# A change to a kernel

A Trainium2 kernel in raw Bass. Each change is traced through the code before it is run; then its result is given, and at the end why.

## The inputs

From the reference program:

~~~python
D_MODEL = 1024
BATCH = 1
SEQ = 1024
DEPTH = 2
DEC_BATCH = 1
DEC_SEQ = 64
PAST_LEN = 2048
CHUNK = 64
N_EVEN = (DEPTH + 1) // 2
N_ODD = DEPTH // 2
EPS = 1e-6
A_HEADS = 16
A_KV_HEADS = 4
A_HEAD_DIM = 64
A_GROUP = A_HEADS // A_KV_HEADS
A_WIDTH = A_HEADS * A_HEAD_DIM
WINDOW = 128
WIN_CHUNKS = -(-WINDOW // CHUNK)
WIN_ROWS = WIN_CHUNKS * CHUNK
B_HEADS = 4
B_DK = 128
B_DV = 256
B_WIDTH = B_HEADS * B_DV
B_LOWRANK = 16
B_GATE_NORM = 16.0
C_WIDTH = 1536
C_BLOCKS = 8
C_BLOCK = C_WIDTH // C_BLOCKS
CONV_W = 4
LRU_C = 8.0
MIX_EVEN = A_WIDTH + B_WIDTH
SPLIT_EVEN = (A_WIDTH, A_KV_HEADS * A_HEAD_DIM, A_KV_HEADS * A_HEAD_DIM,
              B_HEADS * B_DK, B_HEADS * B_DK, B_WIDTH, B_LOWRANK, MIX_EVEN)
IN_EVEN = sum(SPLIT_EVEN)
IN_ODD = 2 * C_WIDTH
kernel_name = "hybrid_swa_gla_rglru_stream_step"
~~~

## The kernel

This version passes the check below. Parts that the changes do not touch are left out, as marked.

~~~python
from contextlib import ExitStack
import numpy as np
import concourse.bass as bass
from concourse import mybir
F32 = mybir.dt.float32
F32R = mybir.dt.float32r
ALU = mybir.AluOpType
ACT = mybir.ActivationFunctionType
AX = mybir.AxisListType
P = 128
DM = 1024
SEQ, DEC = 1024, 64
LIVE = SEQ + DEC
NCH = 3
CW = 364
TOK = NCH * CW
KD = DM // P
EPS = 1e-6
CHUNK = 64
NCK = LIVE // CHUNK
A_HEADS, A_KV, A_DIM = 16, 4, 64
WIN = 128
# ... lines 23 to 27 left out
MIX = 16
OFF_Q, OFF_K, OFF_V, OFF_BQ, OFF_BK, OFF_BV, OFF_LR, OFF_G = 0, 1024, 1280, 1536, 2048, 2560, 3584, 3600
PIECE = 1024
PC_LR, PC_K, PC_V = 0, 1, 3
PC_A, A_PCS = 5, 4
PC_B0 = PC_A + A_KV * A_PCS
# ... lines 34 to 39 left out
USE_A = (2, 1)
USE_A1 = (USE_A[0] + 2, USE_A[1] + 2)
USE_B0 = USE_A1[0] + 4 * (A_KV - 1)
USE_B = (USE_B0 + 3, USE_A1[1])
# ... lines 44 to 49 left out
VC_SINK = 30
VC_C = 46
VB = 12
VC_ALL = VC_C + KC * VB
CC_ID, CC_CAUSAL, CC_DIST = 0, 128, 256
# ... lines 55 to 70 stand in the diff
    return 3 + 3 * m + n
def tile_rows(t):
    return DEC if t == NT - 1 else P
def build_program(nc, xT, weights, vecs_d, consts_d, wlr_d, kc_d, vc_d, sg_d,
                  yT, k_out, v_out, gla_p_out, gla_s_out, conv_out, lru_out):
    k_all = nc.dram_tensor("k_scratch", (A_KV, A_DIM, SEQ + WIN + DEC), F32).ap()
    x1_d = nc.dram_tensor("x1_scratch", (KD, P, TOK), F32).ap()
    ctx = ExitStack()
    with ctx:
        at_byte = [32 * -(-nc.sbuf_base // 32)]
        def sb(name, shape, dt=F32, at=None):
            size = 4 * int(np.prod(shape[1:]))
            if at is None:
                at = at_byte[0]
                at_byte[0] += 32 * -(-size // 32)
            return nc.alloc_sbuf_tensor_at(name, shape, dt, offset=at)
        def sem(name):
            return ctx.enter_context(nc.semaphore(name))
        H = sb("H", [P, MIX, TOK], F32R)
        y_at = at_byte[0]
        Y = sb("Y", [P, MIX, TOK])
        Yr = sb("Yr", [P, MIX, TOK], F32R, at=y_at)
        raw = sb("raw", [P, 2, PIECE])
        w_hi = sb("w_hi", [P, 2, PIECE], F32R)
        w_lo = sb("w_lo", [P, 2, PIECE], F32R)
        vecs = sb("vecs", [P, VC_ALL])
        consts = sb("consts", [P, CC_ALL])
# ... lines 98 to 106 stand in the diff
        cur_n = sb("cur_n", [P, 3, 4])
        lamt = sb("lamt", [P, KC])
        cvo = sb("cvo", [P, KC, 2 * EXT])
        lro = sb("lro", [P, KC, 2])
        arena_at = at_byte[0]
        arena = sb("arena", [P, ARENA])
        ur = sb("ur", [P, 2, 3, TOK], F32R, at=arena_at)
        def part(at, *shape):
            n = int(np.prod(shape))
            assert at + n <= ARENA
            v = arena[:, at:at + n]
            if len(shape) == 2:
                return v.rearrange("p (a b) -> p a b", a=shape[0])
            if len(shape) == 3:
                return v.rearrange("p (a b c) -> p a b c", a=shape[0], b=shape[1])
            return v
        X = part(0, KD, TOK)
        sq = part(KD * TOK, TOK)
        res = part(9 * TOK, 2, TOK)
        acc = part(ARENA - 2 * TOK, TOK)
        rb = part(ARENA - TOK, TOK)
        diag = part(9 * TOK, NT, P)
# ... lines 129 to 143 stand in the diff
        kg = part(3 * TOK, TOK)
        kd = part(4 * TOK, TOK)
        sq2 = part(2 * TOK, 2, TOK)
        gs = part(5 * TOK, 2, TOK)
        tb = part(7 * TOK, 2, TOK)
        Vb = part(7 * TOK, NT, 256)
        o0 = 7 * TOK + NT * 256
        kdT = part(o0, 2, P)
        aT = part(o0 + 512, 2, P)
        St = part(o0 + 768, 3, 256)
        Sst = part(o0 + 1536, 256)
        qs, ks = gs[:, 0, :], gs[:, 1, :]
        elast = part(o0 + 1792, NCK)
        qf = part(o0 + 1792 + NCK, NCK)
        kf = part(o0 + 1792 + 2 * NCK, NCK)
        etile = part(o0 + 1792 + 3 * NCK, NT)
        assert o0 + 1792 + 3 * NCK + NT <= ARENA - 2 * TOK
        xc = part(6 * TOK, 1104)
        tr, ti, aa, th, sa = (part(6 * TOK + 1104 + n * TOK, TOK) for n in range(5))
        gc = th
        U = Y[:, 12:15, :]
        cgz = Y[:, 15, :]
        ps = ctx.enter_context(nc.psum_tensor("ps", [P, 8, 512], F32))
        sets = [ps[:, 0:3, :], ps[:, 3:6, :]]
        def chunks(ap):
# ... lines 169 to 181 stand in the diff
        ones_set, w_hi_done, w_split = sem("ones_set"), sem("w_hi_done"), sem("w_split")
        half_done, piece_done = sem("half_done"), sem("piece_done")
        drained = [sem("drained0"), sem("drained1")]
        acc_zero, sq_done, acc_done, ssq_done = sem("acc_zero"), sem("sq_done"), sem("acc_done"), sem("ssq_done")
        ms_done, std_done, rt_done, diag_done = sem("ms_done"), sem("std_done"), sem("rt_done"), sem("diag_done")
# ... lines 187 to 197 stand in the diff
            "bias_ready", "lora_done", "z_act", "z_sub", "gc_done"))
        q_ready, k0_ready, q0_ready, ks_done, e_done, kd_done, s0_ready, b_gate = (sem(n) for n in (
            "q_ready", "k0_ready", "q0_ready", "ks_done", "e_done", "kd_done", "s0_ready", "b_gate"))
        el_done, y_zeroed = sem("el_done"), sem("y_zeroed")
        at_done, kdt_done, at_masked, kdT_done = (sem(n) for n in (
            "at_done", "kdt_done", "at_masked", "kdT_done"))
        tf_set, f_done = sem("tf_set"), sem("f_done")
        gds_done, s_upd, go_done, go_saved = sem("gds_done"), sem("s_upd"), sem("go_done"), sem("go_saved")
        sq2_done, sq2_added, gn_done, gn_std, gn_rstd, gs_done, bn_done, b_done = (sem(n) for n in (
            "sq2_done", "sq2_added", "gn_done", "gn_std", "gn_rstd", "gs_done", "bn_done", "b_done"))
        y_hi_done, y_lo_done = sem("y_hi_done"), sem("y_lo_done")
        lam_act, nsp_ready, cur_ready, xc_zeroed = (sem(n) for n in (
            "lam_act", "nsp_ready", "cur_ready", "xc_zeroed"))
        cv_step, cv_done, u_hi_done, u_lo_done, cvo_done = (sem(n) for n in (
            "cv_step", "cv_done", "u_hi_done", "u_lo_done", "cvo_done"))
        c_tanh, c_a, c_w, c_sqrt, c_iu, c_b, c_scan, c_gy, c_y = (sem(n) for n in (
# ... lines 214 to 216 left out
        def _(sp):
# ... lines 218 to 225 left out
        def _(pool):
# ... lines 227 to 247 left out
        def _(pe):
            def project(s, kts, piece, rhs_hi, rhs_lo, st, first=True, last=True, at0=0, ready=None, half_end=3):
                for n, k in enumerate(kts):
# ... lines 251 to 255 left out
                    for m, (lw, rx) in enumerate(((w_hi, rhs_hi), (w_lo, rhs_hi), (w_hi, rhs_lo))):
                        for c in range(NCH):
                            mm = pe.matmul(sets[st][:, c, 0:CW], lw[:, s, w], rx[:, k, c * CW:(c + 1) * CW],
# ... lines 259 to 263 left out
            H_hi, H_lo = H[:, 0:KD, :], H[:, KD:2 * KD, :]
# ... lines 265 to 268 left out
            def sum_squares(n):
                pe.wait_ge(acc_done, KD * (n + 1))
                for t in range(NT):
                    m = TOK - SEQ if t == NT - 1 else P
                    mm = pe.matmul(ps[0:m, 7, t:t + 1], acc[:, t * P:t * P + m], ones[:, 0:1], start=True, stop=True)
                mm.then_inc(ssq_done, 1)
            def broadcast(n, bank):
# ... lines 276 to 279 left out
                mm = pe.matmul(ps[:, bank, CW:CW + TOK - SEQ], ones, diag[:, NT - 1, 0:TOK - SEQ],
                               start=True, stop=True)
                mm.then_inc(bc_done, 1)
            def project_v(piece, base, between=None):
                for t in range(NT):
# ... lines 285 to 289 left out
                    for k in K8:
                        if t == 0 and k % 2 == 0:
                            pe.wait_ge(w_split, 2 * piece + (k // 2 + 1))
                        wk = slice((k % 4) * 256, (k % 4) * 256 + 256)
                        s = 1 - k // 4
                        for n, (lx, rw) in enumerate(((H_hi, w_hi), (H_hi, w_lo), (H_lo, w_hi))):
                            mm = pe.matmul(ps[0:m, 6 + t % 2, 0:256], lx[:, k, t * P:t * P + m], rw[:, s, wk],
                                           start=(k == 0 and n == 0), stop=(k == KD - 1 and n == 2))
                        if t == NT - 1 and k % 2:
# ... lines 299 to 306 stand in the diff
                             ready=(h_lo_done, 0))
                if k == KD - 1:
                    mm.then_inc(piece_done, 1)
            for k in range(3):
                low_rank_input(k)
            for k in K8:
                if k + 3 < KD:
                    low_rank_input(k + 3)
                b = project(1, [k], PC_K, H_hi, H_lo, 1, first=(k == 0), last=(k == KD - 1), at0=k)
            b.then_inc(piece_done, 1)
            pe.wait_ge(drained[0], 1)
            for k in K8:
# ... lines 319 to 322 left out
                a = project(0, [k], PC_K + 1, H_hi, H_lo, 0, first=(k == 0), last=(k == KD - 1), at0=k)
            a.then_inc(piece_done, 1)
            pe.wait_ge(rb_done, 1)
            project_v(PC_V, 0)
            for n in range(A_PCS):
# ... lines 328 to 367 stand in the diff
                pe.wait_ge(drained[0], before)
                for c in range(NCH):
# ... lines 370 to 413 stand in the diff
                project_v(piece, NT * (i + 1), None if last else lambda: low_rank(i + 1, u0))
                pe.wait_ge(q_ready, i + 1)
                if not last:
                    pe.wait_ge(drained[0], u0 + 1)
                pe.wait_ge(v_free, NT * (i + 2))
                T0 = NT * i
                def front(t):
                    r = tile_rows(t)
# ... lines 422 to 424 left out
                    cols = slice(t * P, t * P + r)
                    mm = pe.matmul(ps[0:r, t % 2, 0:r], kg[:, cols], qg[:, cols], start=True, stop=True)
                    if r == P:
                        mm = pe.matmul(ps[0:CHUNK, t % 2, CHUNK:P], kd[:, t * P:t * P + CHUNK],
                                       qg[:, t * P + CHUNK:(t + 1) * P], start=True, stop=True)
                    mm.then_inc(at_done, 1)
                    pe.transpose(ps[0:r, 2 + 3 * (t % 2), 0:P], ks[:, cols], ident).then_inc(kdt_done, 1)
                def back(t):
# ... lines 433 to 445 left out
                    for e in range(2):
# ... lines 447 to 452 left out
                        mm = pe.matmul(ps[:, 3 + t % 2, e * P:e * P + r], state, qs[:, t * P:t * P + r],
# ... lines 454 to 468 left out
                for c in range(NCH):
                    mm = pe.matmul(sets[1][:, c, 0:CW], ones, sq2[:, 0, c * CW:(c + 1) * CW], start=True, stop=True)
# ... lines 471 to 501 left out
            def out_tile(s, kt, half, k, piece, ready):
                row = half * kt + k
                mm = project(1 - s, [row], piece, H, Yr, s, first=(row == 0), last=(row == 2 * kt - 1), at0=k,
# ... lines 505 to 509 left out
            def odd_group(i, p, first=False):
# ... lines 511 to 513 left out
                for n in range(3):
                    if first and n < 2:
                        for k in K8:
# ... lines 517 to 520 left out
                            mm = project(1 - n, [k], piece + n, H_hi, H_lo, n, first=(k == 0), last=(k == KD - 1),
# ... lines 522 to 526 left out
                for m in range(3):
                    kts = ((0, 1), (0, 1, 2), (1, 2))[m]
                    for n in range(2):
# ... lines 530 to 533 left out
                        project((p + 2 * m) % 2, kts, piece + 3 + 2 * m, U_hi, U_lo, v % 2, at0=4 * n,
                                half_end=None).then_inc(piece_done if n else half_done, 1)
# ... lines 536 to 541 left out
            with pe.Fori(1, 2) as i:
# ... lines 543 to 548 left out
        def _(act):
            act.wait_ge(ones_set, 1)
            act.activation(lamt[:, 0:1], ones[:, 0:1], ACT.Square)
            act.dma_start(vecs[:, :], vecs_d).then_inc(vecs_in, 16)
# ... lines 553 to 559 stand in the diff
            def norm_roots(n):
                act.wait_ge(ms_done, n + 1)
                act.activation(rT[:, 0:NT - 1], rT[:, 0:NT - 1], ACT.Sqrt)
                act.activation(rT[0:TOK - SEQ, NT - 1:NT], rT[0:TOK - SEQ, NT - 1:NT], ACT.Sqrt).then_inc(std_done, 1)
            def norm_copy(n, bank):
                act.wait_ge(bc_done, n + 1)
                act.activation(rb[:, 0:SEQ].rearrange("p (a n) -> p a n", a=2), ps[:, 6:8, :], ACT.Copy)
                act.activation(rb[:, SEQ:TOK], ps[:, bank, CW:CW + TOK - SEQ], ACT.Copy).then_inc(rb_done, 1)
            act.wait_ge(vecs_in, 16)
            for b in range(KD):
                act.wait_ge(x_in[b], 16)
                split_h(0, b)
                if b:
                    act.wait_ge(acc_done, b)
                act.activation(sq, X[:, b, :], ACT.Square).then_inc(sq_done, 1)
            act.dma_start(k_all[:, :, SEQ:SEQ + WIN], kc_d).then_inc(k_all_in, 16)
            act.dma_start(V[:, 8, :], vc_d).then_inc(vcache_in, 16)
            act.wait_ge(piece_done, PC_LR + 1)
            act.activation(chunks(blr_raw), setv(0), ACT.Copy).then_inc(drained[0], 1)
            norm_roots(0)
            norm_copy(0, 5)
            for b in range(2):
                act.wait_ge(drained[1 - b], b + 1)
                for dst, c0, c1, d0, done in ((k_all, 0, SEQ, 0, k_all_in), (k_all, SEQ, LIVE, SEQ + WIN, k_all_in),
                                              (k_out, SEQ - WIN, LIVE, 0, k_saved)):
                    act.dma_start(dst[2 * b:2 * b + 2, :, d0:d0 + c1 - c0].rearrange("g d n -> (g d) n"),
# ... lines 586 to 595 stand in the diff
                if t < NT - 1:
                    act.wait_ge(v_done, t + 1)
                else:
                    act.wait_ge(piece_done, PC_V + 2)
                act.activation(V[0:r, t if t < 8 else 9, :], ps[0:r, 6 + t % 2, 0:256], ACT.Copy,
                               scale=rT[0:r, t:t + 1]).then_inc(v_free, 1)
            act.wait_ge(v_free, NT)
            act.dma_start(v_out[0:P, :], V[:, 7, :]).then_inc(v_saved, 16)
            act.dma_start(v_out[P:P + DEC, :], V[0:DEC, 9, :]).then_inc(v_saved, 16)
            def gate_tanh_of(st, use):
                act.wait_ge(drained[st], use)
                act.activation(gt, gz, ACT.Tanh, scale=0.5).then_inc(gate_tanh, 1)
            for n in range(2):
                gate_tanh_of(n, USE_A[n] + 1)
            def gate_bias(h):
                act.activation(cur_b[:, 0:1], vecs[:, bass.ds(VC_BLR + h, 1)], ACT.Copy).then_inc(bias_ready, 1)
            def log_gate(h, steps=range(3)):
                if 0 in steps:
                    act.wait_ge(lora_done, h + 1)
                    act.dma_start(wlr_cur[:, :], one(wlr_d, h + 1)).then_inc(wlr_in, 16)
                    act.activation(chunks(E), setv(0), ACT.Abs, bias=cur_b[:, 0:1]).then_inc(z_act, 1)
                if 1 in steps:
                    act.wait_ge(z_act, 3 * h + 1)
                    act.activation(E, E, ACT.Exp, scale=-1.0).then_inc(z_act, 1)
                if 2 in steps:
                    act.wait_ge(z_act, 3 * h + 2)
# ... lines 622 to 666 stand in the diff
                act.wait_ge(gc_done, h + 1)
# ... lines 668 to 675 stand in the diff
                if t < NT - 1:
                    act.wait_ge(v_done, (NT - 1) * (i + 1) + t + 1)
                else:
                    act.wait_ge(piece_done, PC_B + B_PCS * i + 2)
                act.activation(Vb[0:r, t, :], ps[0:r, 6 + t % 2, 0:256], ACT.Copy, scale=rT[0:r, t:t + 1])\
# ... lines 681 to 684 left out
            def head(i, last):
                piece = PC_B + B_PCS * i
                act.dma_start(Sst, one(sg_d, i)).then_inc(gstate_in, 16)
# ... lines 688 to 820 left out
            for b in range(KD):
                act.wait_ge(xn_done, b + 1)
                act.dma_start(yT[b], X[:, b, :]).then_inc(y_saved, 16)
            act.wait_ge(y_saved, 16 * KD)
            act.wait_ge(small_saved, 32)
            act.wait_ge(gla_saved, 32 * B_HEADS)
            act.wait_ge(k_saved, 32)
# ... lines 828 to 835 stand in the diff
                dve.wait_ge(h_hi_done, KD * n + b + 1)
                dve.scalar_tensor_tensor(H[:, KD + b, :], X[:, b, :], vecs[:, VC_N[n] + b:VC_N[n] + b + 1],
                                         H[:, b, :].bitcast(F32), ALU.mult, ALU.subtract).then_inc(h_lo_done, 1)
            def norm_factors(n):
                dve.wait_ge(ssq_done, n + 1)
                parts = [(slice(0, P), slice(0, NT - 1)), (slice(0, TOK - SEQ), slice(NT - 1, NT))]
                for r, c in parts:
                    mm = dve.tensor_scalar(rT[r, c], ps[r, 7, c], 1.0 / DM, EPS, ALU.mult, ALU.add)
                mm.then_inc(ms_done, 1)
                dve.wait_ge(std_done, n + 1)
                for r, c in parts:
                    mm = dve.reciprocal(rT[r, c], rT[r, c])
                mm.then_inc(rt_done, 1)
                dve.wait_ge(rt_done, n + 1)
                dve.tensor_tensor(diag, ident.rearrange("p (a n) -> p a n", a=1).to_broadcast([P, NT, P]),
                                  rT[:, :].rearrange("p (a n) -> p a n", n=1).to_broadcast([P, NT, P]),
# ... lines 852 to 856 left out
            for b in range(KD):
                split_h(0, b)
                if b:
                    dve.wait_ge(acc_done, b)
                dve.wait_ge(sq_done, b + 1)
                dve.tensor_tensor(acc, acc, sq, ALU.add).then_inc(acc_done, 1)
# ... lines 863 to 874 stand in the diff
            dve.tensor_tensor(chunks(kT[:, 0, :]), setv(1), chunks(rb), ALU.mult).then_inc(drained[1], 1)
            dve.wait_ge(piece_done, PC_K + 2)
            dve.tensor_tensor(chunks(kT[:, 1, :]), setv(0), chunks(rb), ALU.mult).then_inc(drained[0], 1)
            dve.tensor_tensor(blrT, blr_raw, rb, ALU.mult).then_inc(blr_ready, 1)
            def gate_in(st, piece, before):
                dve.wait_ge(piece_done, piece + 1)
                if before is not None:
                    dve.wait_ge(gated, before)
                dve.tensor_tensor(chunks(gz), setv(st), chunks(rb), ALU.mult).then_inc(drained[st], 1)
# ... lines 884 to 974 stand in the diff
            dve.memset(kf, 1.0).then_inc(tf_set, 1)
            dve.wait_ge(tf_set, 2)
            def log_gate(h, use):
                dve.wait_ge(z_act, 3 * h + 1)
                dve.tensor_scalar(chunks(Ei), setv(0), cur_b[:, 0:1], 0.0, ALU.add, ALU.min).then_inc(drained[0], 1)
                dve.wait_ge(z_act, 3 * h + 3)
                dve.wait_ge(drained[0], use)
                dve.tensor_tensor(Ei, Ei, E, ALU.subtract).then_inc(z_sub, 1)
                dve.wait_ge(z_sub, h + 1)
                for c in range(0, TOK, CHUNK):
                    e = min(c + CHUNK, TOK)
                    last = dve.tensor_tensor_scan(E[:, c:e], ones[:, 0:e - c], Ei[:, c:e], 0.0, ALU.mult, ALU.add)
                last.then_inc(gc_done, 1)
# ... lines 988 to 1019 left out
            def head(i, last):
# ... lines 1021 to 1058 left out
                def gate_in(n):
                    dve.wait_ge(piece_done, piece + 3 + n)
                    dve.tensor_tensor(chunks(gs[:, n, :]), setv(1 - n), chunks(rb), ALU.mult)\
                       .then_inc(drained[1 - n], 1)
                def gate(n):
                    dve.wait_ge(b_gate, 2 * i + n + 1)
                    dve.scalar_tensor_tensor(gs[:, n, :], tb[:, n, :], 1.0, gs[:, n, :], ALU.add, ALU.mult)\
                       .then_inc(gs_done, 1)
# ... lines 1067 to 1073 left out
                def scale():
# ... lines 1075 to 1174 left out
            def group(g, last):
# ... lines 1176 to 1182 left out
                for n in range(3):
                    st = n % 2
# ... lines 1185 to 1268 left out
        kt = w.shape[0] // P
# ... lines 1270 to 1313 left out
    vecs = np.zeros((P, VC_ALL), dt)
# ... lines 1315 to 1326 left out
    consts = np.zeros((P, CC_ALL), np.float32)
# ... lines 1328 to 1363 left out
~~~

## The check

Each version is built for the chip and then run in the instruction-level simulator with its race detector on. The run must end, and the outputs must be finite and agree with the reference within bounds. A version can fail by a data race, a semaphore race, a deadlock, NaN or inf, wrong values, a read of memory that it has not written, or a refusal by the build. The simulator fills memory that was never written with NaN and refuses most reads of bytes that still belong to an earlier tile.

## Change 1, to the kernel above

~~~diff
--- before.py
+++ after.py
@@ -55,16 +55,14 @@
 CC_SLOPE = CC_DIST + 2 * P
 CC_ALL = CC_SLOPE + A_HEADS
 NT = 9
-ATT_UNITS = 2 * NT
-K0_STEPS = 8
-LR_STEP = 2 * K0_STEPS + 1
+UNITS = 4 * NT
+HEADS = 4
+SLOTS = 2 * NT
 ARENA = 14400
 def one(t, k):
     return t[bass.ds(k, 1)].rearrange("a p n -> p (a n)")
 def slot(t, k, a=0, b=None):
     return t[:, bass.ds(k, 1), a:t.shape[2] if b is None else b].rearrange("p a n -> p (a n)")
-def unit(u):
-    return u % NT, u // NT
 def key_cols(t):
     return (P, 2 * P) if t == 0 else (0, WIN + DEC) if t == NT - 1 else (0, 2 * P)
 def c_use(m, n):
@@ -98,9 +96,8 @@
         ones = sb("ones", [P, P])[:, :]
         wlr_cur = sb("wlr_cur", [P, P])
         rT = sb("rT", [P, NT])
-        sm = sb("sm", [P, 3, 12])
+        sm = sb("sm", [P, 3, 5, HEADS])
         nsink = sb("nsink", [P, A_HEADS])
-        cur_sink = sb("cur_sink", [P, 3, 4])
         cur_b = sb("cur_b", [P, 4])
         cur = sb("cur", [P, 3, VB])
         nsp = sb("nsp", [P, KC, 4])
@@ -129,15 +126,16 @@
         blr_raw = part(9 * TOK + NT * P, TOK)
         blrT = part(ARENA - 2 * TOK, TOK)
         KW = SEQ + WIN + DEC
-        q = part(0, 2, TOK)
+        q_at = part(0, 2, TOK)
         kz = part(2184, 2, KW)
-        Vz = part(4616, 10, 192)
-        Ssb = part(6536, 3, 2, 256)
-        PT = part(8072, 2, 512)
+        Ssb = part(4616, 3, HEADS, 2 * P)
+        PT = part(7688, 2, 2, 4 * P)
+        bt = part(9736, 2, HEADS, 2 * P)
         V = Y[:, 8:11, :].rearrange("p a n -> p (a n)")[:, 0:2560].rearrange("p (a n) -> p a n", a=10)
         gt = Y[:, 12, :]
         gz = Y[:, 13, :]
         kT = Y[:, 14:16, :]
+        q_of = [kT, q_at, kT, q_at]
         E = part(0, TOK)
         Ei = part(TOK, TOK)
         qg = part(2 * TOK, TOK)
@@ -169,13 +167,15 @@
             return ap.rearrange("p (c n) -> p c n", c=NCH)
         def setv(s):
             return sets[s][:, :, 0:CW]
+        def by_head(ap):
+            return ap.rearrange("p (h n) -> p h n", n=P)
         ident = consts[:, CC_ID:CC_ID + P]
         causal = consts[:, CC_CAUSAL:CC_CAUSAL + P]
         dist = consts[:, CC_DIST:CC_DIST + 2 * P]
         w_in = [sem("w_in0"), sem("w_in1")]
         x_in = [sem(f"x_in{b}") for b in range(KD)]
         vecs_in, consts_in, wlr_in, vcache_in = sem("vecs_in"), sem("consts_in"), sem("wlr_in"), sem("vcache_in")
-        k_all_in, kz_in, gstate_in = sem("k_all_in"), sem("kz_in"), sem("gstate_in")
+        k_all_in, kz_in, gstate_in = sem("k_all_in"), [sem("kz_in0"), sem("kz_in1")], sem("gstate_in")
         res_in = [sem("res_in0"), sem("res_in1")]
         x1_saved, k_saved, v_saved, gla_saved = sem("x1_saved"), sem("k_saved"), sem("v_saved"), sem("gla_saved")
         small_saved, y_saved = sem("small_saved"), sem("y_saved")
@@ -187,11 +187,10 @@
         bc_done, rb_done, rt_init, xn_done = sem("bc_done"), sem("rb_done"), sem("rt_init"), sem("xn_done")
         h_hi_done, h_lo_done = sem("h_hi_done"), sem("h_lo_done")
         v_done, v_free = sem("v_done"), sem("v_free")
-        a_zeroed, vz_ready, gate_tanh = sem("a_zeroed"), sem("vz_ready"), sem("gate_tanh")
+        bt_ready, gate_tanh = sem("bt_ready"), sem("gate_tanh")
         gated, blr_ready, es_done = sem("gated"), sem("blr_ready"), sem("es_done")
-        sink_neg, sink_cur = sem("sink_neg"), sem("sink_cur")
-        s_done, s_free, mx_done, nm_done, ds_done = (sem(n) for n in (
-            "s_done", "s_free", "mx_done", "nm_done", "ds_done"))
+        sink_neg = sem("sink_neg")
+        s_done, nm_done, ds_done = (sem(n) for n in ("s_done", "nm_done", "ds_done"))
         exp_done, den_done, rcp_done, p_done = sem("exp_done"), sem("den_done"), sem("rcp_done"), sem("p_done")
         pt_done, pt_free, o_done, o_free = sem("pt_done"), sem("pt_free"), sem("o_done"), sem("o_free")
         bias_ready, lora_done, z_act, z_sub, gc_done = (sem(n) for n in (
@@ -299,8 +298,6 @@
                             mm.then_inc((half_done, piece_done)[k // 2 % 2], 1)
                     if t < NT - 1:
                         mm.then_inc(v_done, 1)
-            pe.sem_inc(pt_done, 3)
-            pe.sem_inc(o_done, 2)
             pe.wait_ge(ones_set, 1)
             def low_rank_input(k):
                 mm = project(0, [k], PC_LR, H_hi, H_lo, 0, first=(k == 0), last=(k == KD - 1), at0=k,
@@ -328,40 +325,54 @@
                 in_block(1 - n % 2, n % 2, PC_A + n, USE_A[n % 2] + n // 2)
             pe.wait_ge(v_free, NT)
             pe.wait_ge(drained[1], USE_A1[1])
-            pe.wait_ge(a_zeroed, 3)
-            def scores(u, U):
-                t, b = unit(u)
+            def scores(U):
+                g, t = divmod(U, NT)
                 r = tile_rows(t)
-                pe.wait_ge(s_free, U + 1)
+                if t == 0:
+                    pe.wait_ge(drained[0], USE_A1[0] + 4 * g)
+                    pe.wait_ge(kz_in[g % 2], 32 * (g // 2) + 32)
+                if U:
+                    pe.wait_ge(nm_done, HEADS * U)
                 k0, k1, c0 = (SEQ, KW, 0) if t == NT - 1 else ((t - 1) * P, (t + 1) * P, 0)
                 if t == 0:
                     k0, c0 = 0, P
-                pe.matmul(ps[0:r, 3 + u % 2, :].rearrange("p (j n) -> p j n", j=2)[:, :, c0:c0 + k1 - k0],
-                          q[:, b, t * P:t * P + r], kz[:, :, k0:k1], start=True, stop=True).then_inc(s_done, 1)
+                for b in range(2):
+                    for j in range(2):
+                        rows = slice(64 * j, 64 * j + 64)
+                        mm = pe.matmul(ps[0:r, 3 + j, 2 * P * b + c0:2 * P * b + c0 + k1 - k0],
+                                       q_of[g][rows, b, t * P:t * P + r], kz[rows, g % 2, k0:k1],
+                                       start=True, stop=True)
+                mm.then_inc(s_done, 1)
             def key_tiles(t):
                 if t == NT - 1:
                     return [(0, 8, P), (1, 9, DEC)]
                 return ([(0, t - 1, P)] if t else []) + [(1, t, P)]
-            def transposes(u, U):
-                t, _ = unit(u)
-                pe.wait_ge(pt_free, U + 1)
+            def transposes(U):
+                t = U % NT
+                r = tile_rows(t)
+                if U:
+                    pe.wait_ge(pt_free, U)
                 pe.wait_ge(p_done, U + 1)
                 for kt, _, rows in key_tiles(t):
                     for j in range(2):
-                        mm = pe.transpose(ps[0:rows, 5 + u % 2, (2 * kt + j) * P:(2 * kt + j + 1) * P],
-                                          Ssb[:, u % 3, j, kt * P:kt * P + rows], ident)
+                        for b in range(2):
+                            at = (2 * j + b) * P
+                            mm = pe.transpose(ps[0:rows, 5 + kt, at:at + r],
+                                              Ssb[0:r, U % 3, 2 * b + j, kt * P:kt * P + rows], ident[0:r, 0:r])
                 mm.then_inc(pt_done, 1)
-            def mix_values(u, U):
-                t, _ = unit(u)
+            def mix_values(U):
+                g, t = divmod(U, NT)
                 r = tile_rows(t)
-                pe.wait_ge(pt_free, U + 3)
-                pe.wait_ge(o_free, U + 1)
+                pe.wait_ge(pt_free, U + 1)
+                if U:
+                    pe.wait_ge(o_free, U)
                 tiles = key_tiles(t)
                 for n, (kt, tile, rows) in enumerate(tiles):
                     for j in range(2):
-                        mm = pe.matmul(ps[:, 7, 0:r], Vz[0:rows, tile, 64 * (1 - j):64 * (1 - j) + P],
-                                       PT[0:rows, u % 2, (2 * kt + j) * P:(2 * kt + j) * P + r],
-                                       start=(n == 0 and j == 0), stop=(n == len(tiles) - 1 and j == 1))
+                        mm = pe.matmul(by_head(ps[64 * j:64 * j + 64, 7, 0:2 * P])[:, :, 0:r],
+                                       V[0:rows, tile, A_DIM * g:A_DIM * (g + 1)],
+                                       by_head(PT[0:rows, U % 2, kt, 2 * P * j:2 * P * (j + 1)])[:, :, 0:r],
+                                       start=(n == 0), stop=(n == len(tiles) - 1))
                 mm.then_inc(o_done, 1)
             def low_rank(h, before):
                 pe.wait_ge(wlr_in, 16 * h + 16)
@@ -370,44 +381,42 @@
                     mm = pe.matmul(sets[0][:, c, 0:CW], wlr_cur[:, :], blrT[:, c * CW:(c + 1) * CW],
                                    start=True, stop=True)
                 mm.then_inc(lora_done, 1)
-            def attend(g, blocks, steps):
-                pe.wait_ge(drained[0], USE_A1[0] + 4 * g)
-                pe.wait_ge(kz_in, 32 * g + 32)
-                pe.wait_ge(vz_ready, g + 1)
-                U = ATT_UNITS * g
-                tiles = -(-3 * KD // steps)
-                for s in range(ATT_UNITS + 3):
-                    if s < ATT_UNITS:
-                        scores(s, U + s)
-                    if 0 <= s - 2 < ATT_UNITS:
-                        transposes(s - 2, U + (s - 2))
-                    if s >= 3:
-                        mix_values(s - 3, U + (s - 3))
-                    if s < blocks * steps:
-                        n, f = s // steps, s % steps
-                        piece = PC_A + A_PCS * (g + 1) + n
-                        if f == 0:
-                            pe.wait_ge(drained[0], USE_A1[0] + 4 * g + n)
-                        for x in range(tiles * f, min(tiles * (f + 1), 3 * KD)):
-                            k, m = x // 3, x % 3
-                            if k % 4 == 0 and m == 0:
-                                pe.wait_ge(w_split, 2 * piece + (k // 4 + 1))
-                            lw, rx = ((w_hi, H_hi), (w_lo, H_hi), (w_hi, H_lo))[m]
-                            for c in range(NCH):
-                                mm = pe.matmul(sets[0][:, c, 0:CW], lw[:, 1 - n % 2, k * P:(k + 1) * P],
-                                               rx[:, k, c * CW:(c + 1) * CW], start=(x == 0), stop=(x == 3 * KD - 1))
-                            if (k, m) == (3, 2):
-                                mm.then_inc(half_done, 1)
-                        if f == steps - 1:
-                            mm.then_inc(piece_done, 1)
-                    if blocks == 2 and s == LR_STEP:
-                        pe.wait_ge(blr_ready, 1)
-                        low_rank(0, USE_B0 + 2)
-            with pe.Fori(0, A_KV - 1) as g:
-                attend(g, A_PCS, 5)
-            attend(A_KV - 1, 2, K0_STEPS)
-            pe.wait_ge(pt_free, A_KV * ATT_UNITS + 2)
-            pe.wait_ge(o_free, A_KV * ATT_UNITS + 1)
+            def fill(g, slot):
+                per = 6 if g < A_KV - 1 else 3
+                n, f = divmod(slot, 24 // per)
+                if n == (4 if g < A_KV - 1 else 2):
+                    return
+                piece = PC_A + A_PCS * (g + 1) + n
+                if f == 0:
+                    pe.wait_ge(drained[0], USE_A1[0] + 4 * g + n)
+                for x in range(per * f, per * (f + 1)):
+                    k, m = x // 3, x % 3
+                    if k % 4 == 0 and m == 0:
+                        pe.wait_ge(w_split, 2 * piece + (k // 4 + 1))
+                    lw, rx = ((w_hi, H_hi), (w_lo, H_hi), (w_hi, H_lo))[m]
+                    for c in range(NCH):
+                        mm = pe.matmul(sets[0][:, c, 0:CW], lw[:, 1 - n % 2, k * P:(k + 1) * P],
+                                       rx[:, k, c * CW:(c + 1) * CW], start=(x == 0), stop=(x == 3 * KD - 1))
+                    if (k, m) == (3, 2):
+                        mm.then_inc(half_done, 1)
+                if per * (f + 1) == 3 * KD:
+                    mm.then_inc(piece_done, 1)
+            for u in range(UNITS):
+                g, t = divmod(u, NT)
+                scores(u)
+                if u >= 2:
+                    mix_values(u - 2)
+                fill(g, 2 * t)
+                if u >= 1:
+                    transposes(u - 1)
+                fill(g, 2 * t + 1)
+            transposes(UNITS - 1)
+            mix_values(UNITS - 2)
+            pe.wait_ge(blr_ready, 1)
+            low_rank(0, USE_B0 + 2)
+            mix_values(UNITS - 1)
+            pe.wait_ge(pt_free, UNITS)
+            pe.wait_ge(o_free, UNITS)
             def gla_head(i, last):
                 u0, u1 = USE_B[0] + 3 * i, USE_B[1] + 3 * i
                 piece = PC_B + B_PCS * i
@@ -553,7 +562,6 @@
             for b in range(1, KD):
                 act.dma_start(X[:, b, :], xT[b]).then_inc(x_in[b], 16)
             act.dma_start(consts[:, :], consts_d).then_inc(consts_in, 16)
-            act.sem_inc(pt_free, 2)
             def split_h(n, b):
                 act.activation(H[:, b, :], X[:, b, :], ACT.Copy, scale=vecs[:, VC_N[n] + b:VC_N[n] + b + 1])\
                    .then_inc(h_hi_done, 1)
@@ -586,10 +594,17 @@
                                   kT[:, b, c0:c1]).then_inc(done, 16)
             def load_keys(g):
                 for j in range(2):
-                    act.dma_start(kz[64 * j:64 * j + 64, j, :], one(k_all, g)).then_inc(kz_in, 16)
+                    act.dma_start(kz[64 * j:64 * j + 64, g % 2, :], k_all[g]).then_inc(kz_in[g % 2], 16)
+            def bias_table(g):
+                for h in range(HEADS):
+                    col = CC_SLOPE + HEADS * g + h
+                    last = act.activation(bt[:, g % 2, h, :], dist, ACT.Copy, scale=consts[:, col:col + 1])
+                last.then_inc(bt_ready, 1)
             act.wait_ge(k_all_in, 80)
-            act.wait_ge(a_zeroed, 3)
+            act.wait_ge(h_lo_done, KD)
+            act.wait_ge(acc_done, KD)
             load_keys(0)
+            load_keys(1)
             act.wait_ge(rt_done, 1)
             for t in range(NT):
                 r = tile_rows(t)
@@ -622,45 +637,43 @@
                     act.activation(E, E, ACT.Ln, bias=1.0).then_inc(z_act, 1)
             act.dma_start(wlr_cur[:, :], wlr_d[0]).then_inc(wlr_in, 16)
             act.activation(cur_b[:, 0:1], vecs[:, VC_BLR:VC_BLR + 1], ACT.Copy).then_inc(bias_ready, 1)
-            def attend(g, more):
-                U = ATT_UNITS * g
-                for s in range(ATT_UNITS + 3):
-                    if s < ATT_UNITS:
-                        t, r3 = unit(s)[0], s % 3
-                        r = tile_rows(t)
-                        c0, c1 = key_cols(t)
-                        act.wait_ge(ds_done, U + s + 1)
-                        for j in range(2):
-                            act.activation(Ssb[0:r, r3, j, c0:c1], Ssb[0:r, r3, j, c0:c1], ACT.Exp,
-                                           bias=sm[0:r, r3, 2 + j:3 + j], scale=float(A_DIM) ** -0.5,
-                                           accum_out=sm[0:r, r3, 6 + j:7 + j])
-                        act.activation(sm[0:r, r3, 8:10], sm[0:r, r3, 4:6], ACT.Exp).then_inc(exp_done, 1)
-                    if not more and s > LR_STEP:
-                        log_gate(0, [s - LR_STEP - 1])
-                    if more and s in (5, 10):
-                        gate_tanh_of(0, USE_A1[0] + 4 * g + s // 5)
-                    if more and s == ATT_UNITS - 1:
-                        load_keys(g + 1)
-                    if 2 <= s < ATT_UNITS + 2:
-                        u = s - 2
-                        t, _ = unit(u)
-                        r = tile_rows(t)
-                        act.wait_ge(pt_done, U + u + 4)
-                        act.wait_ge(o_done, U + u + 1)
-                        if t == NT - 1:
-                            for kt, rows in ((0, P), (1, DEC)):
-                                last = act.activation(
-                                    PT[0:rows, u % 2, 2 * kt * P:2 * (kt + 1) * P].rearrange(
-                                        "p (j n) -> p j n", j=2)[:, :, 0:r],
-                                    ps[0:rows, 5 + u % 2, 2 * kt * P:2 * (kt + 1) * P].rearrange(
-                                        "p (j n) -> p j n", j=2)[:, :, 0:r], ACT.Copy)
-                        else:
-                            c = 2 * P if t == 0 else 0
-                            last = act.activation(PT[:, u % 2, c:512], ps[:, 5 + u % 2, c:512], ACT.Copy)
-                        last.then_inc(pt_free, 1)
-            with act.Fori(0, A_KV - 1) as g:
-                attend(g, True)
-            attend(A_KV - 1, False)
+            def exponents(U):
+                t, r3 = U % NT, U % 3
+                r = tile_rows(t)
+                c0, c1 = key_cols(t)
+                for h in range(HEADS):
+                    act.wait_ge(nm_done, HEADS * U + h + 1)
+                    act.activation(Ssb[0:r, r3, h, c0:c1], Ssb[0:r, r3, h, c0:c1], ACT.Exp,
+                                   bias=sm[0:r, r3, 0, h:h + 1], scale=-1.0, accum_out=sm[0:r, r3, 2, h:h + 1])
+                act.wait_ge(ds_done, U + 1)
+                act.activation(sm[0:r, r3, 3, :], sm[0:r, r3, 1, :], ACT.Exp).then_inc(exp_done, 1)
+            def copy_pt(U):
+                t = U % NT
+                r = tile_rows(t)
+                act.wait_ge(pt_done, U + 1)
+                if U >= 2:
+                    act.wait_ge(o_done, U - 1)
+                for kt in range(1 if t == 0 else 0, 2):
+                    rows = DEC if (kt, t) == (1, NT - 1) else P
+                    last = act.activation(by_head(PT[0:rows, U % 2, kt, :])[:, :, 0:r],
+                                          by_head(ps[0:rows, 5 + kt, :])[:, :, 0:r], ACT.Copy)
+                last.then_inc(pt_free, 1)
+            act.wait_ge(blr_ready, 1)
+            bias_table(0)
+            for u in range(UNITS):
+                g, t = divmod(u, NT)
+                more = g < A_KV - 1
+                if more and t in (2, 4):
+                    gate_tanh_of(0, USE_A1[0] + 4 * g + t // 2)
+                exponents(u)
+                if t == 3 and more:
+                    bias_table(g + 1)
+                if t == 1 and 0 < g < A_KV - 1:
+                    load_keys(g + 1)
+                if u >= 1:
+                    copy_pt(u - 1)
+            copy_pt(UNITS - 1)
+            log_gate(0)
             act.wait_ge(v_saved, 32)
             act.wait_ge(k_saved, 32)
             def decays(h):
@@ -668,8 +681,7 @@
                 act.activation(Ei, E, ACT.Exp, scale=-1.0 / GATE_NORM).then_inc(e_done, 1)
                 act.wait_ge(e_done, 2 * h + 1)
                 act.activation(E, E, ACT.Exp, scale=1.0 / GATE_NORM).then_inc(e_done, 1)
-            act.wait_ge(vz_ready, A_KV)
-            act.wait_ge(o_free, A_KV * ATT_UNITS + 1)
+            act.wait_ge(o_free, UNITS)
             act.wait_ge(y_zeroed, 1)
             def values(i, t):
                 r = tile_rows(t)
@@ -828,8 +840,6 @@
             act.wait_ge(v_saved, 32)
         @block.vector
         def _(dve):
-            dve.sem_inc(s_free, 2)
-            dve.sem_inc(o_free, 1)
             dve.memset(acc, 0.0).then_inc(acc_zero, 1)
             dve.memset(rT[:, :], 1.0).then_inc(rt_init, 1)
             def split_h(n, b):
@@ -863,12 +873,8 @@
             dve.wait_ge(consts_in, 16)
             norm_factors(0)
             dve.wait_ge(h_lo_done, KD)
-            dve.memset(kz[64:P, 0, :], 0.0).then_inc(a_zeroed, 1)
-            dve.memset(kz[0:64, 1, :], 0.0).then_inc(a_zeroed, 1)
-            dve.memset(Vz[:, :, :], 0.0).then_inc(a_zeroed, 1)
             dve.tensor_scalar(nsink[:, :], vecs[:, VC_SINK:VC_SINK + A_HEADS], -1.0, None, ALU.mult)\
                .then_inc(sink_neg, 1)
-            dve.wait_ge(a_zeroed, 3)
             dve.wait_ge(sink_neg, 1)
             dve.wait_ge(rb_done, 1)
             dve.wait_ge(piece_done, PC_K + 1)
@@ -884,91 +890,83 @@
             def gate(k):
                 dve.wait_ge(gate_tanh, k + 1)
                 dve.scalar_tensor_tensor(slot(Y, k), gt, 1.0, gz, ALU.add, ALU.mult).then_inc(gated, 1)
-            def q_in(b, st, piece):
+            def q_in(g, b, st, piece):
                 dve.wait_ge(piece_done, piece + 1)
-                dve.tensor_tensor(chunks(q[:, b, :]), setv(st), chunks(rb), ALU.mult).then_inc(drained[st], 1)
-            def attend(g, more):
-                U = ATT_UNITS * g
-                dve.wait_ge(gated, 2 * g + 2)
-                dve.tensor_copy(Vz[:, 0:9, 64:128], V[:, 0:9, bass.ds(A_DIM * g, A_DIM)])
-                dve.tensor_copy(Vz[0:64, 9, 64:128], V[0:64, 9, bass.ds(A_DIM * g, A_DIM)]).then_inc(vz_ready, 1)
-                dve.tensor_copy(cur_sink[:, 0, :], vecs[:, bass.ds(VC_SINK + 4 * g, 4)])
-                dve.tensor_copy(cur_sink[:, 2, :], consts[:, bass.ds(CC_SLOPE + 4 * g, 4)])
-                dve.tensor_copy(cur_sink[:, 1, :], nsink[:, bass.ds(4 * g, 4)]).then_inc(sink_cur, 1)
-                dve.wait_ge(sink_cur, g + 1)
-                for s in range(ATT_UNITS + 4):
-                    if s >= 4:
-                        u = s - 4
-                        t, b = unit(u)
-                        r = tile_rows(t)
-                        dve.wait_ge(o_done, U + u + 3)
-                        y = slot(Y, 2 * g + b, t * P, t * P + r)
-                        dve.tensor_tensor(y, ps[:, 7, 0:r], y, ALU.mult).then_inc(o_free, 1)
-                    if not more and s in (K0_STEPS, 2 * K0_STEPS):
-                        n = s // K0_STEPS - 1
-                        if n == 0:
-                            dve.wait_ge(k_saved, 32)
-                        dve.wait_ge(piece_done, PC_B0 + n + 1)
-                        dve.tensor_tensor(chunks(kT[:, n, :]), setv(0), chunks(rb), ALU.mult)\
-                           .then_inc(drained[0], 1)
-                    if more and s and s % 5 == 0:
-                        piece = PC_A + A_PCS * (g + 1) + (s // 5 - 1)
-                        if s < 15:
-                            gate_in(0, piece, 2 * g + (s // 5 + 1))
-                        else:
-                            q_in(s // 5 - 3, 0, piece)
-                    if s < ATT_UNITS:
-                        (t, b), r3 = unit(s), s % 3
-                        r = tile_rows(t)
-                        c0, c1 = key_cols(t)
-                        dve.wait_ge(s_done, U + s + 1)
-                        dve.wait_ge(pt_done, U + s + 1)
-                        for j in range(2):
-                            last = dve.scalar_tensor_tensor(
-                                Ssb[0:r, r3, j, c0:c1], dist[0:r, c0:c1], cur_sink[0:r, 2, 2 * b + j:2 * b + j + 1],
-                                ps[0:r, 3 + s % 2, j * 256 + c0:j * 256 + c1], ALU.mult, ALU.add)
-                        last.then_inc(s_free, 1)
-                        dve.wait_ge(s_free, U + s + 3)
-                        dve.tensor_reduce(sm[0:r, r3, 0:2], Ssb[0:r, r3, :, c0:c1], AX.X, ALU.max).then_inc(mx_done, 1)
-                        dve.wait_ge(mx_done, U + s + 1)
-                        dve.scalar_tensor_tensor(sm[0:r, r3, 2:4], sm[0:r, r3, 0:2], -float(A_DIM) ** -0.5,
-                                                 cur_sink[0:r, 1, 2 * b:2 * b + 2], ALU.mult, ALU.min)\
-                           .then_inc(nm_done, 1)
-                        dve.wait_ge(nm_done, U + s + 1)
-                        dve.tensor_tensor(sm[0:r, r3, 4:6], sm[0:r, r3, 2:4], cur_sink[0:r, 0, 2 * b:2 * b + 2],
-                                          ALU.add).then_inc(ds_done, 1)
-                    if 0 <= s - 1 < ATT_UNITS:
-                        u = s - 1
-                        t, r3 = unit(u)[0], u % 3
-                        r = tile_rows(t)
-                        c0, c1 = key_cols(t)
-                        dve.wait_ge(exp_done, U + u + 1)
-                        dve.tensor_tensor(sm[0:r, r3, 8:10], sm[0:r, r3, 8:10], sm[0:r, r3, 6:8], ALU.add)\
-                           .then_inc(den_done, 1)
-                        dve.wait_ge(den_done, U + u + 1)
-                        dve.reciprocal(sm[0:r, r3, 10:12], sm[0:r, r3, 8:10]).then_inc(rcp_done, 1)
-                        dve.wait_ge(rcp_done, U + u + 1)
-                        for j in range(2):
-                            last = dve.tensor_scalar(Ssb[0:r, r3, j, c0:c1], Ssb[0:r, r3, j, c0:c1],
-                                                     sm[0:r, r3, 10 + j:11 + j], 0.5, ALU.mult, ALU.mult)
-                        last.then_inc(p_done, 1)
-                    if more and s in (6, 11):
-                        gate(2 * g + (s // 5 + 1))
+                dve.tensor_tensor(chunks(q_of[g][:, b, :]), setv(st), chunks(rb), ALU.mult).then_inc(drained[st], 1)
+            def logits(U):
+                g, t = divmod(U, NT)
+                r3, r = U % 3, tile_rows(t)
+                c0, c1 = key_cols(t)
+                if t == 0:
+                    dve.wait_ge(bt_ready, g + 1)
+                dve.wait_ge(s_done, U + 1)
+                if U >= 3:
+                    dve.wait_ge(pt_done, U - 2)
+                for h in range(HEADS):
+                    b, j = h // 2, h % 2
+                    col = HEADS * g + h
+                    dve.tensor_tensor_reduce(Ssb[0:r, r3, h, c0:c1], ps[0:r, 3 + j, 2 * P * b + c0:2 * P * b + c1],
+                                             bt[0:r, g % 2, h, c0:c1], -float(A_DIM) ** -0.5, nsink[0:r, col:col + 1],
+                                             ALU.add, ALU.min, accum_out=sm[0:r, r3, 0, h:h + 1]).then_inc(nm_done, 1)
+                dve.wait_ge(nm_done, HEADS * U + HEADS)
+                dve.tensor_tensor(sm[0:r, r3, 1, :], sm[0:r, r3, 0, :],
+                                  vecs[0:r, VC_SINK + HEADS * g:VC_SINK + HEADS * (g + 1)], ALU.add)\
+                   .then_inc(ds_done, 1)
+            def normalize(U):
+                t, r3 = U % NT, U % 3
+                r = tile_rows(t)
+                c0, c1 = key_cols(t)
+                dve.wait_ge(exp_done, U + 1)
+                dve.tensor_tensor(sm[0:r, r3, 3, :], sm[0:r, r3, 3, :], sm[0:r, r3, 2, :], ALU.add)\
+                   .then_inc(den_done, 1)
+                dve.wait_ge(den_done, U + 1)
+                dve.reciprocal(sm[0:r, r3, 4, :], sm[0:r, r3, 3, :]).then_inc(rcp_done, 1)
+                dve.wait_ge(rcp_done, U + 1)
+                w = c1 - c0
+                dve.tensor_tensor(Ssb[0:r, r3, :, c0:c1], Ssb[0:r, r3, :, c0:c1],
+                                  sm[0:r, r3, 4, :].rearrange("p (h n) -> p h n", n=1).to_broadcast([r, HEADS, w]),
+                                  ALU.mult).then_inc(p_done, 1)
+            def attended(U):
+                g, t = divmod(U, NT)
+                r = tile_rows(t)
+                dve.wait_ge(o_done, U + 1)
+                y = Y[:, 2 * g:2 * g + 2, t * P:t * P + r]
+                dve.scalar_tensor_tensor(y, by_head(ps[:, 7, 0:2 * P])[:, :, 0:r], 0.5, y, ALU.mult, ALU.mult)\
+                   .then_inc(o_free, 1)
             for n in range(2):
                 gate_in(n, PC_A + n, n or None)
                 gate(n)
+            dve.wait_ge(k_saved, 32)
+            dve.wait_ge(k_all_in, 80)
             for n in range(2):
-                q_in(n, n, PC_A + 2 + n)
+                q_in(0, n, n, PC_A + 2 + n)
             dve.wait_ge(v_free, NT)
             dve.wait_ge(vcache_in, 16)
-            for st in range(2):
-                dve.wait_ge(drained[st], USE_A1[st])
-            with dve.Fori(0, A_KV - 1) as g:
-                attend(g, True)
-            attend(A_KV - 1, False)
+            dve.wait_ge(gated, 2)
+            for u in range(UNITS):
+                g, t = divmod(u, NT)
+                piece = PC_A + A_PCS * (g + 1)
+                if g < A_KV - 1:
+                    if t in (2, 4):
+                        gate_in(0, piece + t // 2 - 1, 2 * g + t // 2 + 1)
+                    if t in (6, 8):
+                        q_in(g + 1, t // 2 - 3, 0, piece + t // 2 - 1)
+                elif t in (4, 8):
+                    n = t // 4 - 1
+                    dve.wait_ge(piece_done, PC_B0 + n + 1)
+                    dve.tensor_tensor(chunks(kT[:, n, :]), setv(0), chunks(rb), ALU.mult).then_inc(drained[0], 1)
+                if u:
+                    normalize(u - 1)
+                logits(u)
+                if g < A_KV - 1 and t in (2, 4):
+                    gate(2 * g + t // 2 + 1)
+                if u >= 2:
+                    attended(u - 2)
+            normalize(UNITS - 1)
+            attended(UNITS - 2)
+            attended(UNITS - 1)
             dve.wait_ge(v_saved, 32)
             dve.wait_ge(k_saved, 32)
-            dve.wait_ge(vz_ready, A_KV)
             dve.memset(Y[:, KD:MIX, LIVE:TOK], 0.0).then_inc(y_zeroed, 1)
             dve.wait_ge(y_zeroed, 1)
             dve.memset(qf, 1.0).then_inc(tf_set, 1)
~~~

### Trace

1. Hunks in order.
 - Constants: UNITS=36, HEADS=4, SLOTS=18; `unit` is removed.
 - SBUF: `sm` becomes [P,3,5,4]; `cur_sink` is dropped.
 - Arena: `q_at`, `kz`, `Ssb` with four heads, `PT` split by key tile, new `bt`; `Vz` is gone; `q_of` alternates `kT` and `q_at`.
 - Semaphores: `kz_in` becomes a pair, `bt_ready` is new; `a_zeroed`, `vz_ready`, `sink_cur`, `s_free`, `mx_done` and the presets go.
 - PE: scores in banks 3/4, transposes in 5/6, values in 7, fills in sets[0] (banks 0-2).
 - ACT: early key loads, bias tables, per-head Exp, `copy_pt`.
 - DVE: `tensor_tensor_reduce` logits, `normalize`, `attended`, `q_in` into `kT`.

2. Space. TOK=1092, KW=1216. `q_at` 0-2184, `kz` to 4616, `Ssb` +3072 to 7688, `PT` +2048 to 9736, `bt` +2048 to 11784; `blrT` starts at 12216. No live overlap at the top. Outside the arena `sm` goes from 144 to 240 bytes (160 to 256 padded) and `cur_sink` frees 64, a growth of 32 bytes. The listed buffers come to roughly 227,000 bytes (EXT and base unseen) of 229,376; a 32-byte growth is small.

3. Do the new tenants overwrite live bytes? `bt` lies over the end of `sq` (to 9828), `diag` (9828-10980) and `blr_raw` (10980-12072). ACT does `wait_ge(blr_ready, 1)` before `bias_table(0)`; DVE raises it after reading `blr_raw`, and after `rb_done`, which follows the broadcasts that read `diag`. `kz` lies over X: `h_lo_done, KD` and `acc_done, KD` cover both splits and the squares. `PT` over `sq` has the same cover. Closed.

4. `kT` now holds queries of group 0, yet keys leave it by DMA. DVE waits `k_saved, 32` and `k_all_in, 80`; the cache copy gives 16 and four stores give 64, so 80 is the full count. ACT issues them after drained[1]>=1 and drained[0]>=2, both given earlier. Group 2 queries enter `kT` at u=15, after DVE has seen s_done for all of group 0. B-head keys and queries enter at u=31 and u=35, after group 2 ended at u=26. `q_at` is rewritten at u=24, after group 1 ended at u=17. Closed.

5. Keys. `load_keys(0)` and `(1)` give each semaphore 32. Group 2 loads at u=10 into half 0, after ACT has passed nm_done for unit 10, so scores 0-8 are over; PE waits 32*(1)+32=64. Group 3 loads at u=19 into half 1, group 1 being over. Both DMAs of a load are awaited in full. Closed.

6. Scores. Is a bank shared by two row tiles? j=0 uses rows 0-63 and bank 3, j=1 rows 64-127 and bank 4, so different row tiles have different banks. The Trainium skill's PSUM page says `first_mm` clears bits, not data, so b=1 leaves b=0's finished columns. t=0 writes columns 128-255 of each half and logits read 128:256; t=8 writes and reads 0:192. `scores(U)` waits nm_done>=4U, all four reads of U-1. Closed.

7. Logits. The instruction is meant to give -(s+bias)/8 with a running minimum seeded by -sink; that is -max. Exp with scale -1 and this bias gives exp(l-max). `sm` row 1 is -max+sink, row 3 its exponential, row 2 the sum. The 0.5 moved to `attended`. The algebra matches the old one if the positional operands are scale then seed; the Trainium skill does not say. One PSUM and one SBUF tensor input is legal.
 Reuse of `Ssb[U%3]` waits pt_done>=U-2, that is transposes(U-3). `sm` slots are covered by exp_done and nm_done. DVE waits nm_done 4U+4 before the sum, and `den_done` and `rcp_done` guard the other read-backs.

8. Bias tables. ACT writes `bt[(g+1)%2]` at u=9g+3, after nm_done shows group g-1 finished; DVE waits `bt_ready, g+1`. The later `kf` memset at 11774 touches the end of `bt`, whose reads are earlier on DVE and covered by its own `nm_done` waits. Closed.

9. Transposes and values. Head 2b+j goes to column (2j+b)*128 of bank 5+kt; `PT` half j then holds b=0,1. The output at partitions 64j, column 128b, matches Y row 2g+b. In bank 7 the groups for j=0 and j=1 are both open with `start` each. The PSUM page makes the zero region bank x written quadrants: 0-1 against 2-3, so neither clears the other. At t=8 r=64: identity 64x64, key rows 128 and 64, value tiles 8 and 9 correct. At t=0 only kt=1 is written, copied and read.
 `copy_pt(U)` waits o_done>=U-1, which is mix(U-2). PE reads tile 8 of V without waiting `vcache_in` itself; DVE waits it before unit 0's logits, and PE waits `p_done` after that. Closed.

10. Fills and counts. For g<3, four slots per piece: piece 0 ends at t=1, piece 1 at t=3, 2 at t=5, 3 at t=7; drains stand at t=2,4,6,8. drained[0] is 4 at the start, 8, 12, 16 at group ends; `scores` asks 4+4g. Gate at g=0,t=2: gated>=2, drained to 5, tanh waits 5, `gate(2)`. For g=3 eight slots per piece, pieces 21 and 22, drains at t=4,8 giving 17, 18; `low_rank(0, 18)` agrees.

11. Deadlock. At a middle trip u: PE scores(u) needs logits(u-1); mix(u-2) needs copy_pt(u-2), ACT trip u-1, and attended(u-3), DVE trip u-1; transposes(u-1) needs normalize(u-1), which DVE runs before logits(u). A drain at u needs only PE trip u-1. Tail: mix(34) needs attended(33) from DVE trip 35, then low_rank and mix(35). No cycle.

12. The old wait gated>=2g+2 is gone. Groups 1 and 2 are covered by `gate_in` waits (u=11: gated>=4, before attended(9)). For group 3 nothing waits 8: does attended(27), which also reads row 7, race with `gate(7)` at u=22? DVE is strict FIFO per the TensorE page, and DVE has since waited nm_done of many later DVE instructions; the old code relied on the same completion order with one increment on the last of several copies. Since the later completion is awaited, the write has landed.

13. Handover. E overlaps `q_at`; ACT writes E after lora_done, which PE gives after scores(35). `Vb` and `Sst` overlap `PT` and `bt`; ACT waits `o_free, 36`. The columns `LIVE:TOK` of Y's rows 8 to 15, the V rows among them, are zeroed after attended(35). Closed.

14. No certain fault was found. The riskiest new access is the reuse of `kT` for queries, closed by `dve.wait_ge(k_all_in, 80)` and `k_saved, 32`. What remains is the exact contract of `tensor_tensor_reduce` with a per-partition seed. The forecast is a pass.

Verdict before the run: it passes the check (chance of passing: 82 in 100).

### Result

The version passed the check. It also gave the right result on a Trainium2 chip.

## Why change 1 passed

A near version failed with a semaphore race:

~~~text
SemaphoreRace: PE (I-945) waits for semaphore $115 kz_in >= 32, which can be met by Activation (I-7722) (incremented it to 16), Activation (I-7723) (incremented it to 32) and also by Activation (I-7724) (incremented it to 48), Activation (I-7725) (incremented it to 64): on hardware the wait may pass after either.
~~~

From that version to this one:

~~~diff
--- before.py
+++ after.py
@@ -176,5 +176,5 @@
         x_in = [sem(f"x_in{b}") for b in range(KD)]
         vecs_in, consts_in, wlr_in, vcache_in = sem("vecs_in"), sem("consts_in"), sem("wlr_in"), sem("vcache_in")
-        k_all_in, kz_in, gstate_in = sem("k_all_in"), sem("kz_in"), sem("gstate_in")
+        k_all_in, kz_in, gstate_in = sem("k_all_in"), [sem("kz_in0"), sem("kz_in1")], sem("gstate_in")
         res_in = [sem("res_in0"), sem("res_in1")]
         x1_saved, k_saved, v_saved, gla_saved = sem("x1_saved"), sem("k_saved"), sem("v_saved"), sem("gla_saved")
@@ -331,5 +331,5 @@
                 if t == 0:
                     pe.wait_ge(drained[0], USE_A1[0] + 4 * g)
-                    pe.wait_ge(kz_in, 32 * g + 32)
+                    pe.wait_ge(kz_in[g % 2], 32 * (g // 2) + 32)
                 if U:
                     pe.wait_ge(nm_done, HEADS * U)
@@ -595,5 +595,5 @@
             def load_keys(g):
                 for j in range(2):
-                    act.dma_start(kz[64 * j:64 * j + 64, g % 2, :], k_all[g]).then_inc(kz_in, 16)
+                    act.dma_start(kz[64 * j:64 * j + 64, g % 2, :], k_all[g]).then_inc(kz_in[g % 2], 16)
             def bias_table(g):
                 for h in range(HEADS):
~~~

The easiest place to break was the early prefetch. `load_keys(0)` and `load_keys(1)` now stand back to back, so four DMAs are in flight, two per half of `kz`. The near version raised one `kz_in` for all four. Its message says PE's wait `kz_in >= 32` can be met by I-7722 and I-7723, and also by I-7724 and I-7725. Their counts of 48 and 64 make the last two the loads for group 1: each load adds 32, and `load_keys(1)` follows `load_keys(0)` directly.

The DMA skill page gives the reason: the 16 engines finish independently, so increments from a later DMA can fill a shared count before the earlier one has landed. It asks for one semaphore per in-flight slot.

Here `.then_inc(kz_in[g % 2], 16)` and `pe.wait_ge(kz_in[g % 2], 32 * (g // 2) + 32)` give each half its own count: 32 for groups 0 and 1, 64 for groups 2 and 3. Two DMAs of one load may share it because only their full total is awaited. The next load of a half comes at u=10 or u=19, behind `act.wait_ge(nm_done, HEADS * U + h + 1)`. That needs scores of those units, so PE has already passed the wait for 32.

The trace in hindsight. The forecast was right. Step 5 decided it: 32 on each semaphore, 64 for group 2, the reload at u=10 after scores 0-8, "Both DMAs of a load are awaited in full." It did not say that a single count over both prefetches would be ambiguous, and the last step ranked the `kT` reuse as riskiest. The pass settles the doubt of step 7 about the scale and seed operands of `tensor_tensor_reduce`, at least for these inputs, on simulator and chip. Step 2 leaned on sizes that are not printed; the build accepted the kernel. The missing wait for a gated count of 8, discussed in step 12, raised no race report.

To carry over. When a change issues the DMA loads of two buffers back to back, check that no wait for the first can be filled by increments of the second. Give each in-flight buffer its own semaphore, and check that a reload of it is ordered behind the previous wait or behind the increments which that wait counted.
